# A change to a kernel

A Trainium2 kernel in raw Bass for eight cores. Each change is traced through the code before it is run; then its result is given, and at the end why.

## The inputs

From the reference program:

~~~python
D_MODEL = 1024
BATCH = 2
SEQ = 8192
DEPTH = 2
D_MIX = D_MODEL
HEAD_DIM = 64
N_HEADS = 8
N_KV_HEADS = 2
Q_PER_KV = N_HEADS // N_KV_HEADS
D_ATTN = N_HEADS * HEAD_DIM
D_KV = N_KV_HEADS * HEAD_DIM
WINDOW = 128
BLOCK = 128
N_GM_GROUPS = 8
GM_GROUP_DIM = 64
D_GM = N_GM_GROUPS * GM_GROUP_DIM
CHUNK = 128
D_IN = D_ATTN + 2 * D_KV + D_ATTN + 3 * D_GM
EPS = 1e-6
NEG_INF = -1e30
def setup_inputs(seed: int = 0) -> dict:
    key = jax.random.key(seed)
    ks = jax.random.split(key, 12)
    f32 = jnp.float32
    x = jax.random.normal(ks[0], (BATCH, SEQ, D_MODEL), f32)
    c = jax.random.normal(ks[1], (BATCH, D_MODEL), f32)
    w_ada = jax.random.normal(ks[2], (DEPTH, D_MODEL, 3 * D_MODEL), f32) * D_MODEL ** -0.5
    b_ada = jax.random.normal(ks[3], (DEPTH, 3 * D_MODEL), f32) * 0.02
    norm_gain = 1.0 + 0.01 * jax.random.normal(ks[4], (DEPTH, D_MODEL), f32)
    w_in = jax.random.normal(ks[5], (DEPTH, D_MODEL, D_IN), f32) * D_MODEL ** -0.5
    q_gain = 1.0 + 0.01 * jax.random.normal(ks[6], (DEPTH, HEAD_DIM), f32)
    k_gain = 1.0 + 0.01 * jax.random.normal(ks[7], (DEPTH, HEAD_DIM), f32)
    sink = jax.random.normal(ks[8], (DEPTH, N_HEADS), f32) * 0.5
    w_s = jax.random.normal(ks[9], (DEPTH, N_GM_GROUPS, CHUNK, CHUNK), f32) * (0.5 * CHUNK ** -0.5)
    b_s = 1.0 + 0.01 * jax.random.normal(ks[10], (DEPTH, N_GM_GROUPS, CHUNK), f32)
    w_out = jax.random.normal(ks[11], (DEPTH, D_MIX, D_MODEL), f32) * D_MIX ** -0.5
    return {"x": x, "c": c, "w_ada": w_ada, "b_ada": b_ada, "norm_gain": norm_gain,
            "w_in": w_in, "q_gain": q_gain, "k_gain": k_gain, "sink": sink,
            "w_s": w_s, "b_s": b_s, "w_out": w_out}
~~~

## The kernel

This version passes the check below. Parts that the changes do not touch are left out, as marked.

~~~python
import contextlib
import numpy as np
import ml_dtypes
import concourse.bass as bass
import concourse.mybir as mybir
from concourse.bass_utils import run_bass_kernel_spmd
F32 = mybir.dt.float32
BF16 = mybir.dt.bfloat16
AF = mybir.ActivationFunctionType
ALU = mybir.AluOpType
AX = mybir.AxisListType
D = 1024
SEQ = 8192
NCORES = 8
DEPTH = 2
# ... lines 16 to 22 left out
SECS = {"ga": (0, 512), "gg": (512, 512), "u": (1024, 512), "kv": (1536, 256), "vg": (1792, 512), "q": (2304, 512)}
class Queue:
# ... lines 25 to 27 left out
    def wait_ge(self, sem, value):
        if self.passed.get(sem, 0) < value:
            self.h.wait_ge(sem, value)
            self.passed[sem] = value
class Unit:
    def __init__(self, u, blocks, before):
        self.u, self.blocks, self.before = u, blocks, before
# ... lines 35 to 37 left out
        self.mixed = blocks[0][0] != blocks[-1][0]
        self.layer = blocks[0][0]
        self.pair = None
# ... lines 41 to 46 left out
def plan():
    lists = [[(0, 0)]] + [[(0, b), (0, b + 1)] for b in range(1, 18, 2)] + [[(0, 19), (1, 1)]]
    lists += [[(1, b), (1, b + 1)] for b in range(2, 17, 2)] + [[(1, 18)]]
    units, pairs = [], []
# ... lines 51 to 57 left out
    for n in units:
# ... lines 59 to 61 left out
    return units, pairs
def _bc_last(ap, n):
    return bass.AP(tensor=ap.tensor, offset=ap.offset, ap=[list(x) for x in ap.ap] + [[0, n]])
def build_program():
# ... lines 66 to 69 left out
    IN = "ExternalInput"
# ... lines 71 to 74 left out
    gate0_d = dram("gate0", [128, 8, D], F32, IN)
    ada1_d = dram("ada1", [128, 12, 8, 256], F32, IN)
    bada_gate_d = dram("bada_gate", [DEPTH, 1, D], F32, IN)
    w_in = {k: dram("w_" + k, [DEPTH, 128, 8, n], F32, IN) for k, (c, n) in SECS.items()}
    wsT_d = dram("wsT", [DEPTH, 128, 8, 128], F32, IN)
    bs_d = dram("bs", [4, DEPTH, 512], F32, IN)
    w_out = dram("w_out", [DEPTH, 128, 8, D], F32, IN)
# ... lines 82 to 84 left out
    def sb(name, shape, dt):
        return es.enter_context(nc.sbuf_tensor("sb_" + name, list(shape), dt))
    def sem(name):
        return es.enter_context(nc.semaphore(name))
# ... lines 89 to 95 left out
    Kz = [sb(f"Kz{kv}", [128, 8 * 128], BF16) for kv in range(2)]
    Vaug = sb("Vaug", [128, 8, 2, 128], BF16)
    Ec = sb("Ec", [128, 6, 512], BF16)
    WsT = sb("WsT", [128, DEPTH, 8, 128], BF16)
    Rb = sb("Rb", [128, DEPTH, 4, 128], BF16)
    gate_bc = sb("gate_bc", [128, DEPTH, D], F32)
    cond_bf = sb("cond_bf", [128, 8], BF16)
    zer = sb("zer", [128, 16], BF16)
    adacol = sb("adacol", [128, DEPTH, 16], F32)
    Gc = sb("Gc", [128, DEPTH, 8], F32)
    kg8 = sb("kg8", [128, DEPTH], F32)
    es_sl = sb("es_sl", [128, DEPTH, 4], F32)
# ... lines 108 to 128 left out
    bada_col = cols[:, 28:60].rearrange("p (l c) -> p l c", l=DEPTH)
    ng_col = cols[:, 60:76].rearrange("p (l c) -> p l c", l=DEPTH)
    qg_col, kg_col = cols[:, 76:78], cols[:, 78:80]
    sink_col = cols[:, 80:88].rearrange("p (l c) -> p l c", l=DEPTH)
    vsq = qsq[0]
    condbc = xh[:].bitcast(BF16)[:, 0:1024].rearrange("p (k n) -> p k n", k=8)
    ps = [es.enter_context(nc.psum_tensor(f"ps{i}", [128, 512], F32)) for i in range(8)]
    stg = gate_bc[:, 0, 0:512].rearrange("p (a b) -> p a b", a=4)
    stg2 = gate_bc[:, 1, 0:512].rearrange("p (a b) -> p a b", a=4)
    units, pairs = plan()
    place = {blk: (n, i) for n in units for i, blk in enumerate(n.blocks)}
# ... lines 140 to 144 left out
    for k in ("ga", "gg", "kv", "q"):
# ... lines 146 to 148 left out
    ada0_st = [WB[:, 2048 * i:2048 * (i + 1)] for i in range(7)] + [hT[2].rearrange("p a b -> p (a b)")]
    gate0_st = WB[:, 0:8192].rearrange("p (k n) -> p k n", k=8)
    ada1_st = [WB[:, 2048 * i:2048 * (i + 1)].rearrange("p (k n) -> p k n", k=8) for i in range(7)]
    d_cols, d_mats, d_tab, d_bs = sem("d_cols"), sem("d_mats"), sem("d_tab"), sem("d_bs")
    d_gbias = [sem(f"d_gbias{l}") for l in range(DEPTH)]
    d_x = [[sem(f"d_x{s}_{i}") for i in range(2)] for s in range(4)]
    d_st = [[sem(f"d_st{s}_{i}") for i in range(2)] for s in range(4)]
    d_xh, d_wst = sem("d_xh"), sem("d_wsT")
    d_ada0 = [sem(f"d_ada0_{k}") for k in range(8)]
    d_gate0 = [sem(f"d_gate0_{k}") for k in range(2)]
    d_ada1 = [sem(f"d_ada1_{k}") for k in range(7)]
    d_w = {k: sem("d_w" + k) for k in SECS}
    d_wo = [sem(f"d_wo{h}") for h in range(2)]
    s_eps, s_stg, s_rbh, s_rbl, s_rb = sem("s_eps"), sem("s_stg"), sem("s_rbh"), sem("s_rbl"), sem("s_rb")
    s_cond, s_condbc, s_es, s_kg8, s_zero, s_zer = (sem("s_" + n) for n in ("cond", "condbc", "es", "kg8", "zero", "zer"))
    s_ada0, s_g0, s_ada1, s_adad, s_gc = (sem("s_" + n) for n in ("ada0", "g0", "ada1", "adad", "gc"))
    s_xsq, s_ml, s_ms, s_xr, s_tr, s_ht = (sem("s_" + n) for n in ("xsq", "ml", "ms", "xr", "tr", "ht"))
    s_pk, s_ksq, s_kss, s_tkl, s_tk, s_kp = (sem("s_" + n) for n in ("pk", "ksq", "kss", "tkl", "tk", "kp"))
    s_vv, s_va, s_vo = sem("s_vv"), sem("s_va"), sem("s_vo")
    s_ga, s_sg, s_gg, s_sgg, s_u, s_ug = (sem("s_" + n) for n in ("ga", "sg", "gg", "sgg", "u", "ug"))
    s_vg, s_vsq, s_vred, s_svl, s_sv, s_vn, s_gm, s_ygm = (
        sem("s_" + n) for n in ("vg", "vsq", "vred", "svl", "sv", "vn", "gm", "ygm"))
    s_q, s_qsq, s_qss, s_tql, s_tq, s_qn = (sem("s_" + n) for n in ("q", "qsq", "qss", "tql", "tq", "qn"))
    s_sc, s_pt, s_pv, s_dd, s_rl, s_rd, s_t, s_ya = (
        sem("s_" + n) for n in ("sc", "pt", "pv", "dd", "rl", "rd", "t", "ya"))
    s_out, s_om, s_oa = sem("s_out"), sem("s_om"), sem("s_oa")
    groups = []
    for n in units:
        if n.mixed:
# ... lines 178 to 181 left out
        return {6: [9, 10], 7: [11, 12]}.get(g, [g + 3] if g < 6 else [g + 5] if g < 16 else [])
    def turn_at(g):
        us = {7: [10, 11]}.get(g, [g + 3] if g < 7 else [g + 4] if g < 16 else [])
# ... lines 185 to 191 stand in the diff
    def kslot(n, i):
        return (n.u % 4) * 2 + i
    def keys(p, i, r):
# ... lines 195 to 197 left out
    def nth_x(n):
        return sum(m.xslot == n.xslot for m in units[:n.u + 1])
    def x_buf(n, i):
        if n.xslot is None:
            nth = {(0, 0): 1, (10, 0): 2, (10, 1): 3}[n.u, i]
            return xh, d_xh, 16 * nth
        return xres[n.xslot][i], d_x[n.xslot][i], 16 * nth_x(n)
    def stored(n, i):
        return d_st[n.xslot][i], 16 * sum(m.xslot == n.xslot and m.pair is not None for m in units[:n.u + 1])
# ... lines 207 to 213 stand in the diff
        def bank(i):
            if drained[i]:
                pe.wait_ge(*drained[i])
            return ps[i]
        def ada0():
# ... lines 219 to 229 left out
            drained[0] = (s_adad, 1)
        def gate0():
            pe.wait_ge(s_condbc, 1)
            for hf in range(2):
                bk = (0, 2)[hf]
                pg = bank(bk)
                for kc in range(8):
                    pe.wait_ge(d_gate0[kc // 4], 16)
                    m = nc.tensor.matmul(pg[:], lhsT=condbc[:, kc, :], rhs=gate0_st[:, kc, hf * 512:(hf + 1) * 512],
                                         start=(kc == 0), stop=(kc == 7))
                m.then_inc(s_g0, 1)
                drained[bk] = (s_adad, 2 + hf)
        def ada1(g, k, bk):
# ... lines 243 to 258 left out
            drained[bk] = (s_adad, 4 + pc)
        def turn(n, hf, bk):
            tb = bank(bk).bitcast(BF16)
            for c in range(4):
                for i in range(n.n):
                    pe.wait_ge(s_xr, n.before + i + 1)
                    m = nc.tensor.transpose(tb[:, c * 256 + i * 128:c * 256 + (i + 1) * 128],
                                            xr[i][:, (4 * hf + c) * 128:(4 * hf + c + 1) * 128], identb)
            m.then_inc(s_tr, 1)
            drained[bk] = (s_ht, 2 * n.u + hf + 1)
        def k_proj(n, bk):
            H = hT[n.u % 3]
            pk = bank(bk)
            parts = [(i, i + 1) for i in range(2)] if n.mixed else [(0, n.n)]
            for i0, i1 in parts:
                W = woff[n.blocks[i0][0], "kv"]
                pe.wait_ge(d_w["kv"], 16 * (n.blocks[i0][0] + 1))
# ... lines 276 to 281 left out
        def k_norm(n, bk):
            pe.wait_ge(s_ksq, n.u + 1)
            nc.tensor.matmul(ps[bk][:, 256:256 + n.w], lhsT=BD, rhs=ksq[:, 0:n.w], start=True, stop=True
                             ).then_inc(s_kss, 1)
        def v_proj(n, bk):
            H = hT[n.u % 3]
            pv = bank(bk)
            for i in range(n.n):
                W = woff[n.blocks[i][0], "kv"]
                for kc in range(8):
                    m = nc.tensor.matmul(pv[:, i * 128:(i + 1) * 128], lhsT=H[:, kc, i * 128:(i + 1) * 128],
                                         rhs=W[:, kc, 128:256], start=(kc == 0), stop=(kc == 7))
            m.then_inc(s_vv, 1)
            drained[bk] = (s_va, n.u + 1)
        def project(p, sec, jp, bk, signal, freed):
            H = hT[p.unit.u % 3]
            W = woff[p.l, sec]
            pe.wait_ge(d_w[sec], 16 * (p.l + 1))
# ... lines 300 to 308 left out
        def vgm(p, i, bk):
            H = hT[p.unit.u % 3]
            W = woff[p.l, "vg"]
            pe.wait_ge(d_w["vg"], 16 * (p.l + 1))
            o = bank(bk)
            for kc in range(8):
                m = nc.tensor.matmul(o[:], lhsT=H[:, kc, i * 128:(i + 1) * 128], rhs=W[:, kc, :],
                                     start=(kc == 0), stop=(kc == 7))
            m.then_inc(s_vg, 1)
# ... lines 318 to 324 stand in the diff
            for gr in range(8):
                m = nc.tensor.matmul(o[:, (gr // 2) * 128:(gr // 2 + 1) * 128], lhsT=vnpad[i][:, gr, :],
                                     rhs=WsT[:, p.l, gr, :], start=False, stop=(gr == 7), skip_group_check=True)
            m.then_inc(s_gm, 1)
            drained[bk] = (s_ygm, 2 * p.g + i + 1)
        def q_norm(p, jp, bk):
            qss = bank(bk)
            pe.wait_ge(s_qsq, 2 * p.g + jp + 1)
            nc.tensor.matmul(qss[:], lhsT=BD, rhs=qsq[jp][:], start=True, stop=True).then_inc(s_qss, 1)
            drained[bk] = (s_tql, 2 * p.g + jp + 1)
        def score(p, i, kv, r):
            if p is None:
                return
            t = (i * 2 + kv) * 3 + r
# ... lines 339 to 341 left out
            nc.tensor.matmul(sc[:], lhsT=identb, rhs=Ec[:, kv * 3 + r, :], start=True, stop=False)
            n, j = keys(p, i, r)
            pe.wait_ge(s_kp, n.u + 1)
            pe.wait_ge(s_qn, 2 * p.g + 2)
            nc.tensor.matmul(sc[:], lhsT=Kz[kv][:, kslot(n, j) * 128:(kslot(n, j) + 1) * 128],
                             rhs=QnT[p.g % 2][:, :, i * 128:(i + 1) * 128], start=False, stop=True).then_inc(s_sc, 1)
            drained[bk] = (s_pt, 12 * p.g + t + 1)
        def weigh(p, i, kv):
            if p is None:
                return
            bk = 5 + kv
            o = bank(bk)
            for r in range(3):
# ... lines 355 to 357 left out
                pe.wait_ge(s_pt, 12 * p.g + (i * 2 + kv) * 3 + r + 1)
                m = nc.tensor.matmul(o[:], lhsT=Vaug[:, kslot(n, j), kv, :], rhs=PT[kv * 3 + r][:], start=(r == 0),
# ... lines 360 to 362 left out
        def out(p, i, hf, bk):
# ... lines 364 to 366 left out
            for c in range(8):
# ... lines 368 to 374 left out
                m = nc.tensor.matmul(o[:], lhsT=y, rhs=Wout[:, c, hf * 512:(hf + 1) * 512],
                                     start=(c == 0), stop=(c == 7))
            m.then_inc(s_out, 1)
            drained[bk] = (s_oa, 4 * p.g + 2 * i + hf + 1)
# ... lines 379 to 451 stand in the diff
        turn(units[0], 1, 2)
        turn(units[1], 0, 7)
        turn(units[1], 1, 3)
# ... lines 455 to 460 left out
    def scalar_program():
        ac = Queue(nc.scalar)
        def square(gi):
            k = gi % 2
            if gi >= 2:
                ac.wait_ge(s_ml, gi - 1)
            for j, (n, i) in enumerate(groups[gi]):
                x, s, v = x_buf(n, i)
                ac.wait_ge(s, v)
                ac.wait_ge(s_tr, 2 * n.u)
                nc.scalar.activation(out=xr[i][:], in_=x[:], func=AF.Square, accum_out=ssb[k][:, j:j + 1]
                                     ).then_inc(s_xsq, 1)
        def scale(gi):
# ... lines 474 to 476 left out
            ac.wait_ge(s_xsq, n.before + i + 1)
            ac.wait_ge(s_eps, 1)
            if gi >= 2:
                pn, pi = groups[gi - 2][-1]
                ac.wait_ge(s_xr, pn.before + pi + 1)
            nc.scalar.activation(out=msb[k][:, 0:w], in_=ssb[k][:, 0:w], func=AF.Ln, bias=eps_col[:, 0:1],
                                 scale=1.0 / D).then_inc(s_ml, 1)
            ac.wait_ge(s_ml, gi + 1)
            nc.scalar.activation(out=msb[k][:, 0:w], in_=msb[k][:, 0:w], func=AF.Exp, scale=-0.5).then_inc(s_ms, 1)
        def gate_attn(p, jp, bk):
            ac.wait_ge(s_ga, 2 * p.g + jp + 1)
            if p.g >= 2:
                ac.wait_ge(s_t, 2 * (p.g - 2) + 2)
            nc.scalar.activation(out=sg[p.g % 2][:, 2 * jp:2 * jp + 2, :],
                                 in_=ps[bk].rearrange("p (a b) -> p a b", a=2), func=AF.Silu).then_inc(s_sg, 1)
        def gate_gmlp(p, jp, bk):
            ac.wait_ge(s_gg, 2 * p.g + jp + 1)
            ac.wait_ge(s_ug, 2 * p.g)
            nc.scalar.activation(out=sgg[:, 2 * jp:2 * jp + 2, :], in_=ps[bk].rearrange("p (a b) -> p a b", a=2),
                                 func=AF.Silu).then_inc(s_sgg, 1)
        def k_square(n, bk):
            ac.wait_ge(s_pk, n.u + 1)
            ac.wait_ge(s_kss, n.u)
            nc.scalar.activation(out=ksq[:, 0:n.w], in_=ps[bk][:, 0:n.w], func=AF.Square).then_inc(s_ksq, 1)
        def k_scale(n, bk):
            ac.wait_ge(s_kss, n.u + 1)
            ac.wait_ge(s_kp, n.u)
            nc.scalar.activation(out=tk[:, 0:n.w], in_=ps[bk][:, 256:256 + n.w], func=AF.Ln, bias=eps_col[:, 0:1],
                                 scale=1.0 / 64).then_inc(s_tkl, 1)
            ac.wait_ge(s_tkl, n.u + 1)
            nc.scalar.activation(out=tk[:, 0:n.w], in_=tk[:, 0:n.w], func=AF.Exp, scale=-0.5).then_inc(s_tk, 1)
        def v_square(p, i, bk):
# ... lines 509 to 515 stand in the diff
            ac.wait_ge(s_vred, n)
            nc.scalar.activation(out=ssv[i][:], in_=ssv[i][:], func=AF.Ln, bias=eps_col[:, 0:1],
                                 scale=1.0 / 64).then_inc(s_svl, 1)
            ac.wait_ge(s_svl, n)
            nc.scalar.activation(out=ssv[i][:], in_=ssv[i][:], func=AF.Exp, scale=-0.5).then_inc(s_sv, 1)
# ... lines 521 to 527 stand in the diff
            ac.wait_ge(s_qss, n)
            ac.wait_ge(s_qn, n - 2)
            nc.scalar.activation(out=tq[jp][:], in_=ps[bk][:], func=AF.Ln, bias=eps_col[:, 0:1],
                                 scale=1.0 / 64).then_inc(s_tql, 1)
            ac.wait_ge(s_tql, n)
            nc.scalar.activation(out=tq[jp][:], in_=tq[jp][:], func=AF.Exp, scale=-0.5).then_inc(s_tq, 1)
        def prob(p, i, kv, r):
            if p is None:
                return
            t = (i * 2 + kv) * 3 + r
            ac.wait_ge(s_sc, 12 * p.g + t + 1)
            ac.wait_ge(s_pv, 4 * p.g + 2 * i + kv - 1)
            nc.scalar.activation(out=PT[kv * 3 + r][:], in_=ps[3 + t % 2][:], func=AF.Exp).then_inc(s_pt, 1)
        def invert(p, i):
            if p is None:
                return
            n = 2 * p.g + i + 1
            ac.wait_ge(s_dd, 2 * n)
            nc.scalar.activation(out=rden[:], in_=rden[:], func=AF.Ln).then_inc(s_rl, 1)
            ac.wait_ge(s_rl, n)
            nc.scalar.activation(out=rden[:], in_=rden[:], func=AF.Exp, scale=-1.0).then_inc(s_rd, 1)
        def step(g):
# ... lines 550 to 597 stand in the diff
                square(10)
                scale(10)
        ac.wait_ge(d_cols, 16)
# ... lines 601 to 607 left out
        invert(pairs[-1], 1)
    def vector_program():
        ve = Queue(nc.vector)
# ... lines 611 to 616 left out
        def modulate(n, hf, bk):
            tb = ps[bk].bitcast(BF16)
            ve.wait_ge(s_gc, n.blocks[-1][0] + 1)
            if n.u >= 3:
# ... lines 621 to 627 stand in the diff
                for i0, i1 in parts:
                    l = n.blocks[i0][0]
                    kc = 4 * hf + c
                    x = nc.vector.tensor_scalar(
                        out=hT[n.u % 3][:, kc, i0 * 128:i1 * 128], in0=tb[:, c * 256 + i0 * 128:c * 256 + i1 * 128],
                        scalar1=Gc[:, l, kc:kc + 1], scalar2=adacol[:, l, kc:kc + 1], op0=ALU.mult, op1=ALU.add)
            x.then_inc(s_ht, 1)
        def k_place(n, bk):
# ... lines 636 to 640 left out
            parts = [(i, i + 1) for i in range(2)] if n.mixed else [(0, n.n)]
            for i0, i1 in parts:
                l = n.blocks[i0][0]
                for kv in range(2):
                    half = slice(kv * 64, (kv + 1) * 64)
                    x = nc.vector.scalar_tensor_tensor(
                        out=Kz[kv][half, kslot(n, i0) * 128:(kslot(n, i0) + i1 - i0) * 128],
                        in0=ps[bk][half, i0 * 128:i1 * 128], scalar=kg8[half, l:l + 1],
                        in1=tk[half, i0 * 128:i1 * 128], op0=ALU.mult, op1=ALU.mult)
            x.then_inc(s_kp, 1)
        def v_place(n, bk):
            ve.wait_ge(s_vv, n.u + 1)
            ve.wait_ge(s_pv, 4 * done_with(n))
            for i, (l, b) in enumerate(n.blocks):
                v0 = Vaug[:, kslot(n, i), 0, 0:64]
                to = bass.AP(tensor=v0.tensor, offset=v0.offset, ap=[list(v0.ap[0]), [192, 2], [1, 64]])
                x = nc.vector.tensor_scalar(out=to, in0=ps[bk][:, i * 128:(i + 1) * 128].rearrange(
                    "p (a e) -> p a e", a=2), scalar1=vmask[:, b:b + 1], scalar2=None, op0=ALU.mult)
            x.then_inc(s_va, 1)
        def gated_u(p, jp, bk):
            ve.wait_ge(s_u, 2 * p.g + jp + 1)
            ve.wait_ge(s_sgg, 2 * p.g + jp + 1)
            ve.wait_ge(s_ygm, 2 * p.g)
            nc.vector.tensor_tensor(out=ug[:, 2 * jp:2 * jp + 2, :], in0=ps[bk].rearrange("p (a b) -> p a b", a=2),
                                    in1=sgg[:, 2 * jp:2 * jp + 2, :], op=ALU.mult).then_inc(s_ug, 1)
        def v_reduce(p, i):
            n = 2 * p.g + i + 1
            ve.wait_ge(s_vsq, n)
            ve.wait_ge(s_vn, n - 2)
            nc.vector.tensor_reduce(out=ssv[i][:], in_=vsq[:].rearrange("p (g e) -> p g e", e=64), axis=AX.X,
                                    op=ALU.add).then_inc(s_vred, 1)
        def v_norm(p, i, bk):
            n = 2 * p.g + i + 1
            vb = vnpad[i][:, 0, 0:64]
            to = bass.AP(tensor=vb.tensor, offset=vb.offset, ap=[list(vb.ap[0]), [256, 4], [192, 2], [1, 64]])
            rv = ssv[i][:, 0:1]
            by = bass.AP(tensor=rv.tensor, offset=rv.offset, ap=[list(rv.ap[0]), [2, 4], [1, 2], [0, 64]])
            ve.wait_ge(s_sv, n)
            ve.wait_ge(s_gm, n - 2)
            nc.vector.tensor_tensor(out=to, in0=ps[bk].rearrange("p (pr two e) -> p pr two e", two=2, e=64), in1=by,
                                    op=ALU.mult).then_inc(s_vn, 1)
        def mixed(p, i, bk):
            ve.wait_ge(s_gm, 2 * p.g + i + 1)
            ve.wait_ge(s_ug, 2 * p.g + 2)
            ve.wait_ge(s_out, 4 * (p.g - 2) + 2 * i + 2)
            nc.vector.tensor_tensor(out=yTm[p.g % 2][:, :, i * 128:(i + 1) * 128],
                                    in0=ps[bk].rearrange("p (a b) -> p a b", a=4),
                                    in1=ug[:, :, i * 128:(i + 1) * 128], op=ALU.mult).then_inc(s_ygm, 1)
        def q_place(p, jp, bk):
            n = 2 * p.g + jp + 1
            ve.wait_ge(s_q, n)
            ve.wait_ge(s_tq, n)
            ve.wait_ge(s_sc, 12 * (p.g - 1))
            nc.vector.scalar_tensor_tensor(
                out=QnT[p.g % 2][:, 2 * jp:2 * jp + 2, :].rearrange("p a b -> p (a b)"), in0=ps[bk][:],
                scalar=qg_col[:, p.l:p.l + 1], in1=tq[jp][:], op0=ALU.mult, op1=ALU.mult).then_inc(s_qn, 1)
        def denominator(p, i, kv):
            if p is None:
                return
            d = slice(64 * (1 - kv), 64 * (1 - kv) + 64)
            o = slice(64 * kv, 64 * kv + 64)
            ve.wait_ge(s_pv, 4 * p.g + 2 * i + kv + 1)
            ve.wait_ge(s_ya, 2 * p.g + i)
            ve.wait_ge(s_es, 1)
            nc.vector.tensor_tensor(out=rden[o, :].rearrange("p (a b) -> p a b", a=4),
                                    in0=ps[5 + kv][d, :].rearrange("p (a b) -> p a b", a=4),
                                    in1=_bc_last(es_sl[d, p.l, :], 128), op=ALU.add).then_inc(s_dd, 1)
        def attend(p, i):
            if p is None:
                return
            n = 2 * p.g + i + 1
            ve.wait_ge(s_t, n)
            ve.wait_ge(s_out, 4 * (p.g - 1) + 2 * i + 2)
            for kv in range(2):
                h = slice(64 * kv, 64 * kv + 64)
                x = nc.vector.tensor_tensor(out=yTa[i][h], in0=ps[5 + kv][h, :].rearrange("p (a b) -> p a b", a=4),
                                            in1=rden[h, :].rearrange("p (a b) -> p a b", a=4), op=ALU.mult)
            x.then_inc(s_ya, 1)
        def out(p, i, hf, bk):
            if p is None:
                return
            n = 4 * p.g + 2 * i + hf + 1
            cols = slice(hf * 512, (hf + 1) * 512)
            xs = xres[p.unit.xslot][i][:, cols]
            ve.wait_ge(s_out, n)
            ve.wait_ge(s_adad, 3 if p.l == 0 else 15)
            nc.vector.tensor_tensor(out=ps[bk][:], in0=ps[bk][:], in1=gate_bc[:, p.l, cols], op=ALU.mult
                                    ).then_inc(s_om, 1)
            ve.wait_ge(s_om, n)
            nc.vector.tensor_tensor(out=xs, in0=ps[bk][:], in1=xs, op=ALU.add).then_inc(s_oa, 1)
        def ada1(g, k, bk):
# ... lines 732 to 735 left out
            if pc < 8:
                nc.vector.tensor_tensor(out=adacol[:, 1, 2 * pc:2 * pc + 2], in0=ps[bk][:, 0:2],
                                        in1=bada_col[:, 1, 2 * pc:2 * pc + 2], op=ALU.add).then_inc(s_adad, 1)
                if pc == 7:
                    ve.wait_ge(s_adad, 11)
                    nc.vector.scalar_tensor_tensor(out=Gc[:, 1], in0=adacol[:, 1, 8:16], scalar=1.0, in1=ng_col[:, 1],
                                                   op0=ALU.add, op1=ALU.mult).then_inc(s_gc, 1)
            else:
                cols = slice((pc - 8) * 256, (pc - 7) * 256)
# ... lines 745 to 750 stand in the diff
                nc.vector.tensor_copy(out=Rb[:, l], in_=st).then_inc(s_rbh, 1)
                ve.wait_ge(s_rbh, l + 1)
                nc.vector.tensor_tensor(out=st[64:128], in0=st[64:128], in1=Rb[64:128, l], op=ALU.subtract
                                        ).then_inc(s_rbl, 1)
                ve.wait_ge(s_rbl, l + 1)
                nc.vector.tensor_copy(out=Rb[64:128, l], in_=st[64:128]).then_inc(s_rb, 1)
# ... lines 757 to 816 stand in the diff
        nc.vector.memset(eps_col[:], EPS).then_inc(s_eps, 1)
        nc.vector.memset(zer[:], 0.0).then_inc(s_zer, 1)
        nc.vector.memset(gate_bc[:, :, 0:512], 0.0).then_inc(s_stg, 1)
# ... lines 820 to 823 left out
        ve.wait_ge(s_xr, units[0].upto)
# ... lines 825 to 827 left out
        nc.vector.tensor_tensor(out=adacol[:, 0], in0=ps[0][:, 0:16], in1=bada_col[:, 0], op=ALU.add
                                ).then_inc(s_adad, 1)
        ve.wait_ge(s_adad, 1)
        nc.vector.scalar_tensor_tensor(out=Gc[:, 0], in0=adacol[:, 0, 8:16], scalar=1.0, in1=ng_col[:, 0],
                                       op0=ALU.add, op1=ALU.mult).then_inc(s_gc, 1)
        modulate(units[0], 0, 1)
        modulate(units[0], 1, 2)
        modulate(units[1], 0, 7)
        modulate(units[1], 1, 3)
        for g in range(-1, NPAIR):
            step(g)
        attend(pairs[-1], 1)
        out(pairs[-1], 1, 0, 0)
        out(pairs[-1], 1, 1, 1)
    def gpsimd_program():
        po = Queue(nc.gpsimd)
        def load_sec(l, k):
            nc.gpsimd.dma_start(out=woff[l, k], in_=w_in[k][l]).then_inc(d_w[k], 16)
# ... lines 846 to 861 left out
        def weight(p, i):
# ... lines 863 to 865 left out
            po.wait_ge(s_sg, 2 * p.g + 2)
            r = rden[:].rearrange("p (a b) -> p a b", a=4)
            nc.gpsimd.tensor_tensor(out=r, in0=r, in1=sg[p.g % 2][:, :, i * 128:(i + 1) * 128], op=ALU.mult
                                    ).then_inc(s_t, 1)
        def step(g):
            prev, a, b = at_step(g)
# ... lines 872 to 899 stand in the diff
            nc.gpsimd.dma_start(out=ada0_st[kc], in_=ada0_d[:, kc]).then_inc(d_ada0[kc], 16)
        for kv in range(2):
# ... lines 902 to 917 stand in the diff
        weight(pairs[-1], 1)
    def sync_program():
        sy = Queue(nc.sync)
        def load_x(n, i):
# ... lines 922 to 924 left out
            if l == 1:
                frm = x1_d
                sy.wait_ge(*stored(*place[0, b]))
            nc.sync.dma_start(out=x[:], in_=frm[b * 128:(b + 1) * 128, :]).then_inc(s, 16)
        def store(p, i):
# ... lines 930 to 933 left out
            sy.wait_ge(s_oa, 4 * p.g + 2 * i + 2)
            nc.sync.dma_start(out=to, in_=xres[p.unit.xslot][i][:]).then_inc(d_st[p.unit.xslot][i], 16)
        def refill(p):
# ... lines 937 to 939 left out
            for i in range(n.n):
                sy.wait_ge(*stored(p.unit, i))
# ... lines 942 to 944 left out
        sy.wait_ge(s_stg, 1)
        nc.sync.dma_start(out=gate_bc[0:128:32, :, 0:512], in_=bs_d).then_inc(d_bs, 16)
        load_x(units[0], 0)
        for i in range(2):
            load_x(units[1], i)
# ... lines 950 to 962 stand in the diff
        for g in range(-1, NPAIR):
            prev, a, b = at_step(g)
            store(prev, 1)
            refill(prev)
            if g == 5:
                sy.wait_ge(s_ada1, 12)
                load_x(units[10], 0)
            store(a, 0)
            if g == 6:
                sy.wait_ge(s_xr, units[10].before + 1)
                load_x(units[10], 1)
        store(pairs[-1], 1)
        for s in range(4):
            for i in range(2):
                last = max((m for m in units if m.xslot == s and m.pair), key=lambda m: m.u)
                sy.wait_ge(*stored(last, i))
# ... lines 979 to 984 left out
def _host_constants():
# ... lines 986 to 989 left out
    for kv in range(2):
        for r in range(3):
            dist = (128 + ql - kl, np.abs(ql - kl), 128 + kl - ql)[r]
            for j in range(4):
                E[:, kv * 3 + r, j, :] = np.where(dist <= 128, -slopes[kv * 4 + j] * dist, MASKV)
# ... lines 995 to 1008 left out
def make_in_maps(x, c, w_ada, b_ada, norm_gain, w_in, q_gain, k_gain, sink, w_s, b_s, w_out):
# ... lines 1010 to 1014 left out
    cols = {"q": perm, "kv": np.arange(512, 768), "ga": 768 + perm, "u": np.arange(1280, 1792),
            "vg": np.arange(1792, 2304), "gg": np.arange(2304, 2816)}
    rows = np.concatenate([perm, np.arange(512, 1024)])
    shared = {
        "ada0": _rows(w_ada[0][:, 0:2048]),
        "gate0": _rows(w_ada[0][:, 2048:3072]),
        "ada1": np.ascontiguousarray(_rows(w_ada[1]).reshape(128, 8, 12, 256).transpose(0, 2, 1, 3)),
        "bada_gate": np.ascontiguousarray(b_ada[:, 2048:3072].reshape(DEPTH, 1, D)),
        "wsT": np.ascontiguousarray(w_s.transpose(0, 3, 1, 2)),
        "bs": np.ascontiguousarray(np.stack([b_s[:, i % 2::2].reshape(DEPTH, 512) for i in range(4)])),
# ... lines 1025 to 1032 left out
    for core in range(NCORES):
# ... lines 1034 to 1043 left out
        per += [b_ada[l, 0:2048].reshape(16, 128).T for l in range(DEPTH)]
        per += [norm_gain[l].reshape(8, 128).T for l in range(DEPTH)]
        per += [np.tile(g.T, (2, 1)) for g in (q_gain, k_gain)]
        per += [np.repeat(sink[l].reshape(2, 4)[::-1], 64, axis=0) for l in range(DEPTH)]
# ... lines 1048 to 1065 left out
~~~

## The check

Each version is built for the chip and then run in the instruction-level simulator with its race detector on. The run must end, and the outputs must be finite and agree with the reference within bounds. A version can fail by a data race, a semaphore race, a deadlock, NaN or inf, wrong values, a read of memory that it has not written, or a refusal by the build. The simulator fills memory that was never written with NaN and refuses most reads of bytes that still belong to an earlier tile. The race detector takes semaphore waits and drains, with what follows from them, as order. Queue order serves between TensorE's matmuls and transposes, except in the row-tile case below; on another engine it does not order a compute instruction's write after an earlier compute instruction's read, whatever the distance. It also counts as data races, when nothing orders them, two engines on one PSUM bank and 32-partition quadrant, reads included; two matmuls from different row tiles of one tiling mode into one bank and quadrant; and two Pool instructions in which different Q7 cores both read or both write the same 16 partitions, the cores being counted from each operand's start partition. A wait on an engine's compute instruction covers its earlier compute instructions. Most reads of SBUF or PSUM bytes last written under another tensor's name are refused, padding included.

## Change 1, to the kernel above

~~~diff
--- before.py
+++ after.py
@@ -185,7 +185,7 @@
         return [units[u] for u in us]
     def kv_at(g):
         us = {-1: [0, 1], 8: [10, 11]}.get(g, [g + 2] if g < 8 else [g + 3])
-        return [units[u] for u in us]
+        return [units[u] for u in us if u < len(units)]
     def at_step(g):
         p = [pairs[i] if 0 <= i < NPAIR else None for i in (g - 1, g, g + 1)]
         return p[0], p[1], p[2]
@@ -207,7 +207,7 @@
     def after(n):
         return next((m for m in units[n.u + 1:] if m.xslot == n.xslot), None)
     def ada1_piece(g, k):
-        return (g - 1) * 3 + k if 1 <= g <= 4 else None
+        return (g - 2) * 3 + k if 2 <= g <= 5 else None
     def tensor_program():
         pe = Queue(nc.tensor)
         drained = [None] * 8
@@ -318,7 +318,7 @@
             drained[bk] = (s_vn, 2 * p.g + i + 1)
         def gmlp(p, i, bk):
             o = bank(bk)
-            pe.wait_ge(d_wst, 16 * DEPTH)
+            pe.wait_ge(d_wst, 16 * (p.l + 1))
             pe.wait_ge(s_rb, DEPTH)
             nc.tensor.matmul(o[:], lhsT=Lb, rhs=Rb[:, p.l], start=True, stop=False, skip_group_check=True)
             pe.wait_ge(s_vn, 2 * p.g + i + 1)
@@ -379,73 +379,80 @@
         def step(g):
             prev, a, b = at_step(g)
             turns, kvs = turn_at(g), kv_at(g)
-            if b:
-                project(b, "ga", 0, 0, s_ga, s_sg)
-                project(b, "ga", 1, 7, s_ga, s_sg)
-                project(b, "gg", 0, 2, s_gg, s_sgg)
-                project(b, "gg", 1, 1, s_gg, s_sgg)
-                ada1(g, 0, 0)
+            late = g == 1
+            if a:
+                project(a, "ga", 0, 0, s_ga, s_sg)
+                project(a, "ga", 1, 7, s_ga, s_sg)
+                project(a, "gg", 0, 2, s_gg, s_sgg)
+                project(a, "gg", 1, 1, s_gg, s_sgg)
+            ada1(g, 0, 0)
+            score(a, 0, 0, 0)
+            if not late:
                 out(prev, 1, 0, 0)
-                score(a, 0, 0, 0)
+            score(a, 0, 0, 1)
+            if not late:
                 out(prev, 1, 1, 7)
-                score(a, 0, 0, 1)
-                project(b, "u", 0, 2, s_u, s_ug)
-                ada1(g, 1, 0)
-                score(a, 0, 0, 2)
-                project(b, "u", 1, 1, s_u, s_ug)
-                ada1(g, 2, 7)
-                score(a, 0, 1, 0)
-            else:
-                score(a, 0, 0, 0)
-                score(a, 0, 0, 1)
-                score(a, 0, 0, 2)
-                score(a, 0, 1, 0)
-                out(prev, 1, 0, 0)
-                out(prev, 1, 1, 7)
+            score(a, 0, 0, 2)
+            if a:
+                vgm(a, 0, 2)
+            score(a, 0, 1, 0)
+            if a:
+                project(a, "u", 0, 1, s_u, s_ug)
+            weigh(a, 0, 0)
+            score(a, 0, 1, 1)
+            if a:
+                project(a, "u", 1, 7, s_u, s_ug)
             if len(turns) > 1:
                 turn(turns[0], 0, 7)
-                turn(turns[0], 1, 2)
+                turn(turns[0], 1, 0)
             for n in kvs[:-1]:
                 k_proj(n, 0)
                 v_proj(n, 7)
                 k_norm(n, 0)
-            k_proj(kvs[-1], 0)
-            weigh(a, 0, 0)
-            score(a, 0, 1, 1)
-            if b:
-                vgm(b, 0, 2)
-            k_norm(kvs[-1], 0)
+            if kvs:
+                k_proj(kvs[-1], 0)
             score(a, 0, 1, 2)
-            v_proj(kvs[-1], 7)
-            if b:
-                vgm(b, 1, 1)
+            if a:
+                vgm(a, 1, 1)
+            if kvs:
+                k_norm(kvs[-1], 0)
             weigh(a, 0, 1)
             score(a, 1, 0, 0)
+            if late:
+                gate0()
+                for i in range(2):
+                    out(prev, i, 0, 2)
+                    out(prev, i, 1, 7)
+            if kvs:
+                v_proj(kvs[-1], 2)
             if b:
-                project(b, "q", 0, 0, s_q, s_qn)
+                project(b, "q", 0, 7, s_q, s_qn)
             score(a, 1, 0, 1)
+            if a:
+                gmlp(a, 0, 0)
             if b:
                 project(b, "q", 1, 2, s_q, s_qn)
             score(a, 1, 0, 2)
             if b:
-                gmlp(b, 0, 1)
-                q_norm(b, 0, 7)
+                q_norm(b, 0, 1)
             weigh(a, 1, 0)
+            if turns:
+                turn(turns[-1], 0, 0)
             score(a, 1, 1, 0)
             if b:
-                q_norm(b, 1, 1)
-            if turns:
-                turn(turns[-1], 0, 7)
+                q_norm(b, 1, 7)
+            if a:
+                gmlp(a, 1, 1)
             score(a, 1, 1, 1)
-            if b:
-                gmlp(b, 1, 0)
-            if g == 0:
-                gate0()
-            out(a, 0, 0, 1)
+            if g != 0:
+                out(a, 0, 0, 2)
+            ada1(g, 1, 1)
             score(a, 1, 1, 2)
             if turns:
-                turn(turns[-1], 1, 2)
-            out(a, 0, 1, 7)
+                turn(turns[-1], 1, 0)
+            ada1(g, 2, 1)
+            if g != 0:
+                out(a, 0, 1, 7)
             weigh(a, 1, 1)
         pe.wait_ge(d_mats, 16)
         turn(units[0], 0, 1)
@@ -509,7 +516,7 @@
             n = 2 * p.g + i + 1
             ac.wait_ge(s_vg, n)
             ac.wait_ge(s_vred, n - 1)
-            ac.wait_ge(s_qss, 2 * p.g)
+            ac.wait_ge(s_qss, 2 * p.g + 2)
             nc.scalar.activation(out=vsq[:], in_=ps[bk][:], func=AF.Square).then_inc(s_vsq, 1)
         def v_scale(p, i):
             n = 2 * p.g + i + 1
@@ -521,7 +528,7 @@
         def q_square(p, jp, bk):
             ac.wait_ge(s_q, 2 * p.g + jp + 1)
             ac.wait_ge(s_qss, 2 * p.g + jp - 1)
-            ac.wait_ge(s_vred, 2 * p.g + 2)
+            ac.wait_ge(s_vred, 2 * p.g)
             nc.scalar.activation(out=qsq[jp][:], in_=ps[bk][:], func=AF.Square).then_inc(s_qsq, 1)
         def q_scale(p, jp, bk):
             n = 2 * p.g + jp + 1
@@ -550,48 +557,52 @@
             prev, a, b = at_step(g)
             kvs, norms = kv_at(g), norm_at(g)
             invert(prev, 1)
-            if b:
-                gate_attn(b, 0, 0)
-                gate_attn(b, 1, 7)
-                gate_gmlp(b, 0, 2)
-                gate_gmlp(b, 1, 1)
+            if a:
+                gate_attn(a, 0, 0)
+                gate_attn(a, 1, 7)
+                gate_gmlp(a, 0, 2)
+                gate_gmlp(a, 1, 1)
             if g == 7:
                 square(11)
                 scale(11)
             prob(a, 0, 0, 0)
             prob(a, 0, 0, 1)
             prob(a, 0, 0, 2)
+            if a:
+                v_square(a, 0, 2)
             prob(a, 0, 1, 0)
+            prob(a, 0, 1, 1)
+            if a:
+                v_scale(a, 0)
             for n in kvs[:-1]:
                 k_square(n, 0)
                 k_scale(n, 0)
-            k_square(kvs[-1], 0)
-            prob(a, 0, 1, 1)
-            if b:
-                v_square(b, 0, 2)
-            k_scale(kvs[-1], 0)
+            if kvs:
+                k_square(kvs[-1], 0)
             prob(a, 0, 1, 2)
-            if b:
-                v_scale(b, 0)
+            if a:
+                v_square(a, 1, 1)
+            if kvs:
+                k_scale(kvs[-1], 0)
+            if a:
+                v_scale(a, 1)
+            prob(a, 1, 0, 0)
             if norms:
                 gi = 12 if g == 7 else norms[0]
                 square(gi)
                 scale(gi)
+            invert(a, 0)
             if b:
-                v_square(b, 1, 1)
-            invert(a, 0)
-            prob(a, 1, 0, 0)
-            if b:
-                v_scale(b, 1)
-                q_square(b, 0, 0)
+                q_square(b, 0, 7)
             prob(a, 1, 0, 1)
             if b:
                 q_square(b, 1, 2)
             prob(a, 1, 0, 2)
             if b:
-                q_scale(b, 0, 7)
-                q_scale(b, 1, 1)
+                q_scale(b, 0, 1)
             prob(a, 1, 1, 0)
+            if b:
+                q_scale(b, 1, 7)
             prob(a, 1, 1, 1)
             prob(a, 1, 1, 2)
             if g == 6:
@@ -621,7 +632,8 @@
                 m = units[n.u - 3]
                 ve.wait_ge(s_vv, m.u + 1)
                 if m.pair:
-                    ve.wait_ge(s_q, 2 * m.pair.g + 2)
+                    ve.wait_ge(s_vg, 2 * m.pair.g + 2)
+                    ve.wait_ge(s_u, 2 * m.pair.g + 2)
             ve.wait_ge(s_tr, 2 * n.u + hf + 1)
             parts = [(i, i + 1) for i in range(2)] if n.mixed else [(0, n.n)]
             for c in range(4):
@@ -745,6 +757,13 @@
                 ve.wait_ge(d_gbias[1], 16)
                 nc.vector.tensor_tensor(out=gate_bc[:, 1, cols], in0=ps[bk][:, 0:256], in1=gate_bc[:, 1, cols],
                                         op=ALU.add).then_inc(s_adad, 1)
+        def gate0():
+            ve.wait_ge(d_gbias[0], 16)
+            for hf in range(2):
+                ve.wait_ge(s_g0, hf + 1)
+                cs = slice(hf * 512, (hf + 1) * 512)
+                nc.vector.tensor_tensor(out=gate_bc[:, 0, cs], in0=ps[(0, 2)[hf]][:], in1=gate_bc[:, 0, cs],
+                                        op=ALU.add).then_inc(s_adad, 1)
         def tables():
             ve.wait_ge(d_bs, 16)
             for l, st in enumerate((stg, stg2)):
@@ -757,60 +776,65 @@
         def step(g):
             prev, a, b = at_step(g)
             turns, kvs, norms = turn_at(g), kv_at(g), norm_at(g)
+            late = g == 1
             attend(prev, 1)
             if g == -1:
                 tables()
             ada1(g, 0, 0)
-            out(prev, 1, 0, 0)
-            out(prev, 1, 1, 7)
+            if not late:
+                out(prev, 1, 0, 0)
+                out(prev, 1, 1, 7)
             if g == 7:
                 normed(11)
-            if b:
-                gated_u(b, 0, 2)
-            ada1(g, 1, 0)
-            if b:
-                gated_u(b, 1, 1)
-            ada1(g, 2, 7)
+            if a:
+                v_reduce(a, 0)
+                gated_u(a, 0, 1)
+            denominator(a, 0, 0)
+            if a:
+                v_norm(a, 0, 2)
+                gated_u(a, 1, 7)
             if g == 7:
                 modulate(turns[0], 0, 7)
-                modulate(turns[0], 1, 2)
+                modulate(turns[0], 1, 0)
             for n in kvs[:-1]:
                 v_place(n, 7)
                 k_place(n, 0)
-            denominator(a, 0, 0)
-            if b:
-                v_reduce(b, 0)
-                v_norm(b, 0, 2)
-            k_place(kvs[-1], 0)
-            v_place(kvs[-1], 7)
+            if a:
+                v_reduce(a, 1)
             denominator(a, 0, 1)
+            if kvs:
+                k_place(kvs[-1], 0)
+            if a:
+                v_norm(a, 1, 1)
+            if late:
+                gate0()
+                for i in range(2):
+                    out(prev, i, 0, 2)
+                    out(prev, i, 1, 7)
+            if kvs:
+                v_place(kvs[-1], 2)
             if norms:
                 normed(12 if g == 7 else norms[0])
+            attend(a, 0)
+            if a:
+                mixed(a, 0, 0)
             if b:
-                v_reduce(b, 1)
-                v_norm(b, 1, 1)
-            attend(a, 0)
-            if b:
-                mixed(b, 0, 1)
-                q_place(b, 0, 0)
+                q_place(b, 0, 7)
             denominator(a, 1, 0)
+            if turns:
+                modulate(turns[-1], 0, 0)
             if b:
                 q_place(b, 1, 2)
+            if a:
+                mixed(a, 1, 1)
+            if g != 0:
+                out(a, 0, 0, 2)
+            ada1(g, 1, 1)
             if turns:
-                modulate(turns[-1], 0, 7)
-            if b:
-                mixed(b, 1, 0)
-            if g == 0:
-                for hf in range(2):
-                    ve.wait_ge(s_g0, hf + 1)
-                    ve.wait_ge(d_gbias[0], 16)
-                    cs = slice(hf * 512, (hf + 1) * 512)
-                    nc.vector.tensor_tensor(out=gate_bc[:, 0, cs], in0=ps[(0, 2)[hf]][:], in1=gate_bc[:, 0, cs],
-                                            op=ALU.add).then_inc(s_adad, 1)
-            out(a, 0, 0, 1)
-            if turns:
-                modulate(turns[-1], 1, 2)
-            out(a, 0, 1, 7)
+                modulate(turns[-1], 1, 0)
+            ada1(g, 2, 1)
+            if g != 0:
+                out(a, 0, 1, 7)
             denominator(a, 1, 1)
             if g == 6:
                 normed(10)
@@ -872,28 +896,28 @@
             weight(prev, 1)
             for n in kv_at(g):
                 ones(n)
-            if g == 7:
+            if g == 8:
                 po.wait_ge(s_u, 18)
                 load_sec(1, "u")
             if g == 9:
                 po.wait_ge(s_out, 36)
                 load_wout(1)
             weight(a, 0)
-            if g == 0:
+            if g == 1:
                 po.wait_ge(s_g0, 2)
                 for pc in range(7):
                     load_ada1(pc)
-            if g == 2:
+            if g == 3:
                 for pc in range(7, 10):
                     load_ada1(pc)
-            if g == 3:
+            if g == 4:
                 for pc in range(10, 12):
                     load_ada1(pc)
-            if g == 4:
+            if g == 5:
                 po.wait_ge(s_ada1, 12)
                 for k in ("ga", "gg", "kv", "q"):
                     load_sec(1, k)
-            if g == 7:
+            if g == 8:
                 po.wait_ge(s_vg, 18)
                 load_sec(1, "vg")
         for kc in range(8):
@@ -902,16 +926,15 @@
             nc.gpsimd.memset(Kz[kv][:], 0.0)
         nc.gpsimd.memset(vnpad[0][:], 0.0)
         nc.gpsimd.memset(vnpad[1][:], 0.0).then_inc(s_zero, 1)
-        for k in ("ga", "gg", "u", "kv", "vg"):
+        for k in ("q", "kv", "ga", "gg", "vg", "u"):
             load_sec(0, k)
-        for l in range(DEPTH):
-            nc.gpsimd.dma_start(out=WsT[:, l], in_=wsT_d[l]).then_inc(d_wst, 16)
-        load_sec(0, "q")
+        nc.gpsimd.dma_start(out=WsT[:, 0], in_=wsT_d[0]).then_inc(d_wst, 16)
         po.wait_ge(s_ada0, 1)
         for h in range(2):
             nc.gpsimd.dma_start(out=gate0_st[:, 4 * h:4 * h + 4], in_=gate0_d[:, 4 * h:4 * h + 4]
                                 ).then_inc(d_gate0[h], 16)
         load_wout(0)
+        nc.gpsimd.dma_start(out=WsT[:, 1], in_=wsT_d[1]).then_inc(d_wst, 16)
         po.wait_ge(d_cols, 16)
         for g in range(-1, NPAIR):
             step(g)
@@ -950,13 +973,13 @@
         sy.wait_ge(d_ada0[5], 16)
         for i in range(2):
             load_x(units[2], i)
-        sy.wait_ge(d_w["ga"], 16)
+        sy.wait_ge(d_w["q"], 16)
         nc.sync.dma_start(out=Ec[:], in_=e_d).then_inc(d_tab, 16)
         sy.wait_ge(s_rb, DEPTH)
         for l in range(DEPTH):
             nc.sync.dma_start(out=gate_bc[:, l, :], in_=bada_gate_d[l].partition_broadcast(128)
                               ).then_inc(d_gbias[l], 16)
-        sy.wait_ge(d_w["vg"], 16)
+        sy.wait_ge(d_w["ga"], 16)
         for n in units[3:5]:
             for i in range(2):
                 load_x(n, i)
~~~

### Trace

1. Hunks, in order.
- `kv_at` filters `u < len(units)`. `ada1_piece` moves from g 1..4 to 2..5.
- `gmlp` waits `d_wst` at `16 * (p.l + 1)`, formerly `16 * DEPTH`.
- PE `step`: ga/gg/u/vgm/gmlp move from b to a; banks 0, 1, 2, 7 are reassigned; gate0 and pair 0's outs sit at g=1 (`late`).
- ACT: the `s_qss` and `s_vred` counts for `vsq = qsq[0]` change; `step` is reordered.
- DVE: `modulate` waits `s_vg` and `s_u` instead of `s_q`; `gate0` is factored out; `step` is reordered.
- Pool: the load steps move by one; the section order changes; `WsT` is split, layer 0 early and layer 1 after `load_wout(0)`, both on `d_wst`.
- Sync: waits on `d_w["q"]` and `d_w["ga"]` replace `ga` and `vg`.

2. `kv_at`: the last trip g=16 gives unit 19. There are 1+9+1+8+1 = 20 units, so the filter drops nothing in the range -1..16.

3. `ada1_piece`: g=2 gives 0,1,2 and g=5 gives 9,10,11. Does `s_adad` still count in order? ada0 gives 1, gate0 at g=1 gives 2 and 3, and piece pc gives 4+pc. Piece 7 makes 11, matching `ve.wait_ge(s_adad, 11)`. Layer 1's 15 is reached at g=5, before pair 9. Loads: 7 slots. Pieces 0-6 load at g=1 after `s_g0` 2; pieces 7-9 load at g=3 and 10-11 at g=4, each before its use. Pieces 0-2 are consumed at g=2 and 3-5 at g=3, so the reused slots are free in time. The slot wait itself inside `load_ada1` is left out.

4. PE banks, middle step: ga0 0, ga1 7, gg0 2, gg1 1, ada1 0, out(prev) 0 and 7, vgm0 2, u0 1, u1 7, k 0, vgm1 1, v 2, q0 7, gmlp0 0, q1 2, qss0 1, turn 0, qss1 7, gmlp1 1, out 2, ada1 1, turn 0, ada1 1, out 7. ACT uses the same numbers (`v_square(a, 0, 2)`, `q_square(b, 0, 7)`, `q_scale(b, 0, 1)`), and so does DVE (`gated_u(a, 0, 1)`, `v_norm(a, 1, 1)`, `mixed(a, 0, 0)`). Each reuse goes through `bank()` on the last DVE or ACT reader: qss1 in 7 waits `s_qn` of jp 0, whose `q_place` waited `s_tq`, later than ACT's `q_square`. No unguarded bank pair appears.

5. First trip, g=-1: a is None, kvs=[0,1], turns=[2]. v_proj(0) uses bank 7, drained by unit 1's `s_ht`; v_proj(1) uses bank 2, drained by unit 0's second half. q0 waits `s_va` 1 and q1 waits `s_va` 2. DVE places v0, k0, k1, v1 in the same order as PE issues, so this trip proceeds.

6. g=1, possible deadlock: gate0 needs bank 0 drained by `s_kp` (`k_place` precedes DVE `gate0`) and bank 2 drained by `s_vn` 3. Pair 0's outs run 1..4 in `s_out`, in the DVE order. `attend(a, 0)` needs `s_out` 2, issued by PE before. Pool's `weight(a, 0)` precedes its `s_g0` wait. Sync's `store(a, 0)` at g=0 merely blocks until g=1, and unit 5's refill follows before step 2's norm. No cycle.

7. g=5: Pool waits `s_ada1` 12 after `weight(a, 0)`. PE reaches `ada1(5, 2, 1)` without `weight(a, 1)`, which belongs to step 6. At g=8 the wait for `s_u` 18 needs only `weight(prev, 1)`, already issued. g=7 and 8 with two kv or turn units: turn(10) in bank 7 waits `s_ug`, and `modulate(10)` follows `gated_u(a, 1, 7)`. No cycle.

8. `vsq` against `qsq[0]`: `v_square` of pair g waits `s_qss` 2g+2, which PE met at step g-1. `q_square` of pair g+1 waits `s_vred` 2g+2. Both sharing directions are ordered by these values.

9. hT reuse: `modulate` of unit g+3 overwrites unit g, whose last readers are the u and vgm matmuls of pair g-1. `s_vg` and `s_u` at 2(g-1)+2 cover them, and the earlier ga, gg and q on PE. At g=7 unit 11 overwrites unit 8 (pair 7); `s_vg` 16 is issued before `turn(11)`, so there is no hang.

10. sg, sgg, ug, yTm: `gate_attn` waits `s_t` 2(g-2)+2, `gate_gmlp` waits `s_ug` 2g, `gated_u` waits `s_ygm` 2g. One buffer per pair now suffices.

11. `d_wst`. Two DMAs increment it by 16: `WsT[:, 0]` before `po.wait_ge(s_ada0, 1)`, and `WsT[:, 1]` after `load_wout(0)`. Layer 0's `gmlp` at g=0 waits for 16. Can the second DMA's increments meet that wait? The second would have to be issued after the first completed, or after PE's wait. The printed Pool lines between are `po.wait_ge(s_ada0, 1)`, the gate0 loads and `load_wout(0)`. `s_ada0` comes from PE's ada0 matmuls, at start-up before any `d_wst` wait, so it implies nothing about it. No printed line makes Pool wait on `d_wst`, and the second issue precedes `step(-1)`, while the PE wait is in step 0.

12. Could same-queue order close this? The Trainium skill's DMA page says two DMAs on one engine or queue are not ordered in completion, and that with a shared semaphore a wait for the first's count can pass on the second's early engine completions. So 16 can be a mixture, with `WsT[:, 0]` still partly unwritten: a wait that different increments can meet. Formerly the wait was 32, the total, which admits no mixture. Inside `load_wout` some lines are left out; none printed suggests a `d_wst` wait there.

13. Comparable shared counts: `d_w[k]` layer 1 is issued only after `s_ada1` 12, `s_u` 18 or `s_vg` 18, all later than PE's 16 wait. `d_ada0`, `d_gate0` and `d_gbias` have one semaphore per transfer. Only `d_wst` has two transfers in flight with an intermediate wait.

14. Sync: `d_w["q"]` and `d_w["ga"]` are issued by Pool without waiting on Sync; no cycle.

15. Weighing: banks, buffers and cross-engine order close. The open fault is `pe.wait_ge(d_wst, 16 * (p.l + 1))` at 16 with both `WsT` DMAs unordered. It is met at pair 0's first `gmlp`, and the detector should report a semaphore race there; the possible early read of `WsT[:, 0]` is its consequence and ranks behind.

Verdict before the run: it fails with a semaphore race (chance of passing: 7 in 100).

### Result

The version failed with a semaphore race.

~~~text
SemaphoreRace: PE (I-521) waits for semaphore $123 d_wsT >= 16, which can be met by Pool (I-8935) (incremented it to 16) and also by Pool (I-8941) (incremented it to 32): on hardware the wait may pass after either.
~~~

## Trying a fix

Steps 11 and 12 found this fault: I-521 is PE's first `gmlp` wait at 16, I-8935 the `WsT[:, 0]` transfer and I-8941 the `WsT[:, 1]` one. Pool must learn that the first has landed before it issues the second; one wait there keeps the split.

~~~diff
--- before.py
+++ after.py
@@ -935,4 +935,5 @@
                                 ).then_inc(d_gate0[h], 16)
         load_wout(0)
+        po.wait_ge(d_wst, 16)
         nc.gpsimd.dma_start(out=WsT[:, 1], in_=wsT_d[1]).then_inc(d_wst, 16)
         po.wait_ge(d_cols, 16)
~~~

The second transfer's increments now come after those that PE's wait at 16 counted, so only the first can meet it; layer 1 waits for the total of 32. The new Pool wait depends on a transfer already issued and on no compute engine, so it adds no cycle. No semaphore or memory is added. The remaining risk is a second fault in the large reordering that this message hid; the printed banks, buffers and counts show none. Chance of passing: 85 in 100.

The patched version passed the check.

The run confirms that `po.wait_ge(d_wst, 16)` before the `WsT[:, 1]` load cures the fault in the simulator (the patched version was not run on a chip). The cause says Pool "must learn that the first has landed"; a semaphore per layer, as `d_gbias` has, would also do. The wait gives up the overlap of the two `WsT` loads and holds Pool's later instructions, `step(-1)` included, until layer 0's load has landed.

## Why change 1 failed

The rule is the message's: where several DMAs share a semaphore, increments that a wait does not count must be ordered after the wait or after the increments that it counts; otherwise they may meet it instead. The Trainium skill's DMA page supports it: with two DMAs in flight on one semaphore, a wait for the first's count can pass on the second's early engine completions. Before the change the wait was `16 * DEPTH`, the total of both loads, which no partial count satisfies. On a chip layer 0's matmul could read a partly landed `WsT[:, 0]`. Harm is possible; it was not run.

The trace in hindsight. The trace's verdict was right. Step 11 decided it, by listing the Pool lines between the two `WsT` loads and finding no `d_wst` wait; step 12 gave the rule.

Step 5's "in the same order as PE issues" is loose: PE issues `k_proj(n, 0)` before `v_proj(n, 7)`, but `k_place` reads `tk`, which needs the `k_norm` issued after that `v_proj`, so the conclusion stands.

Step 10's "One buffer per pair now suffices" is too broad: `sg` and `yTm` are still indexed `p.g % 2`, and the `s_t` wait at 2(g-2)+2 is enough only with two buffers. The step names no wait for reusing `yTm`; it is `ve.wait_ge(s_out, 4 * (p.g - 2) + 2 * i + 2)` in `mixed`.

Step 13's "Only `d_wst` has two transfers in flight" leans on left-out lines for `load_wout` and `load_ada1`. Step 12 likewise assumes no hidden wait in `load_wout`; the failing result settles that. The patched version has no second fault that the check reports.

To carry over. When a wait on a semaphore shared by several DMAs is for less than their total, as after a change that lowers it, check that the later DMA is issued only after that wait has passed or after the counted transfer has landed; otherwise add a wait for that landing before the later DMA, or give each transfer its own semaphore.
